# A change to a kernel

A Trainium2 kernel in raw Bass for eight cores. Each change is traced through the code before it is run; then its result is given, and at the end why.

## The inputs

From the reference program:

~~~python
D_MODEL = 1024
BATCH = 4
SEQ = 8192
DEPTH = 2
A_WIDTH = D_MODEL // 2
CONV_WIDTH = 3
B_WIDTH = D_MODEL // 2
POOL_WINDOWS = (2, 4, 8, 16)
B_GROUPS = len(POOL_WINDOWS)
B_GROUP_DIM = B_WIDTH // B_GROUPS
EVEN_IN = 4 * A_WIDTH + 2 * B_WIDTH
EVEN_MIX = A_WIDTH + B_WIDTH
C_WIDTH = D_MODEL
C_HEADS = 8
C_HEAD_DIM = C_WIDTH // C_HEADS
CHUNK = 128
ODD_IN = 3 * C_WIDTH
N_EVEN = (DEPTH + 1) // 2
N_ODD = DEPTH // 2
EPS = 1e-6
def setup_inputs(seed: int = 0) -> dict:
    key = jax.random.key(seed)
    ks = jax.random.split(key, 16)
    f32 = jnp.float32
    nrm = lambda k, shape, s: jax.random.normal(k, shape, f32) * s
    return {
        "x": nrm(ks[0], (BATCH, SEQ, D_MODEL), 1.0),
        "pre_norm": 1.0 + nrm(ks[1], (DEPTH, D_MODEL), 0.05),
        "post_norm": 1.0 + nrm(ks[2], (DEPTH, D_MODEL), 0.05),
        "even_w_in": nrm(ks[3], (N_EVEN, D_MODEL, EVEN_IN), D_MODEL ** -0.5),
        "even_conv_w": nrm(ks[4], (N_EVEN, CONV_WIDTH, A_WIDTH), CONV_WIDTH ** -0.5),
        "even_pool_w": nrm(ks[5], (N_EVEN, B_GROUPS, B_GROUP_DIM, B_GROUP_DIM), B_GROUP_DIM ** -0.5),
        "even_pool_scale": 1.0 + nrm(ks[6], (N_EVEN, B_WIDTH), 0.1),
        "even_w_out": nrm(ks[7], (N_EVEN, EVEN_MIX, D_MODEL), EVEN_MIX ** -0.5),
        "odd_w_in": nrm(ks[8], (N_ODD, D_MODEL, ODD_IN), D_MODEL ** -0.5),
        "odd_ln_g": 1.0 + nrm(ks[9], (N_ODD, C_WIDTH), 0.05),
        "odd_ln_b": nrm(ks[10], (N_ODD, C_WIDTH), 0.02),
        "odd_w_s": nrm(ks[11], (N_ODD, C_HEADS, CHUNK, CHUNK), CHUNK ** -0.5),
        "odd_b_s": 1.0 + nrm(ks[12], (N_ODD, C_HEADS, CHUNK), 0.1),
        "odd_w_out": nrm(ks[13], (N_ODD, C_WIDTH, D_MODEL), C_WIDTH ** -0.5),
    }
~~~

## The kernel

This version passes the check below. Parts that the changes do not touch are left out, as marked.

~~~python
import numpy as np
import concourse.bass as bass
import concourse.mybir as mybir
from concourse.bass_utils import run_bass_kernel_spmd
from contextlib import ExitStack
F32 = mybir.dt.float32
BF16 = mybir.dt.bfloat16
AF = mybir.ActivationFunctionType
ALU = mybir.AluOpType
NCORES = 8
D = 1024
T = 512
NT = 8
NB = 2 * NT
HAL = 16
EPS = 1e-6
NA = 120
NA2 = 384
RING = 6
def layer_of(k):
    return 0 if k < NT else 1
def _order():
# ... lines 23 to 28 left out
    st += [("w0", 0, n) for n in range(5, 9)]
    for k in range(NB):
        p, n = k - 1, k + 1
        last = n == NB
        def nxt(*kinds):
            return [] if last else [(kind, n, i) for kind, i in kinds]
        def prv(*kinds):
            return [] if p < 0 else [(kind, p, i) for kind, i in kinds]
# ... lines 37 to 41 left out
        if k == 1:
            head += [("ldr", 0, 0), ("ldr", 0, 1)]
        mid1 = prv(("st", 0), ("ldr", 2))
        mid2 = prv(("st", 1), ("ldr", 3))
        mid2 += [("ldr", k, 0), ("ldr", k, 1)] if k >= 1 else []
        if k + 2 < NB:
            mid2 += [("ldp", k + 2, 0), ("ldp", k + 2, 1)] if k >= 1 else []
        mid3 = prv(("st", 2))
# ... lines 50 to 53 left out
        if k == 1:
            head = [("ldr", 0, 0), ("ldr", 0, 1), ("ldp", 2, 0), ("ldp", 2, 1), ("ldp", 2, 2), ("ldp", 2, 3)]
        def out(u):
            return prv(("out", u), ("pvar", u))
# ... lines 58 to 96 left out
        else:
# ... lines 98 to 116 left out
            st += [("S", k, 7), ("H", k, 7), ("yh", k, 7)]
    k = NB - 1
    st += [("out", k - 1, 3), ("pvar", k - 1, 3), ("pst", k - 1, 3), ("st", k - 1, 3), ("ldr", k, 2), ("ldr", k, 3)]
    for u in range(4):
        st += [("out", k, u), ("pvar", k, u), ("pg", k, u), ("pst", k, u), ("st", k, u)]
    return st
ORDER = _order()
def _numbered(kinds):
    return {s: n + 1 for n, s in enumerate(s for s in ORDER if s[0] in kinds)}
def build_nc():
    TOK = NT * T
# ... lines 128 to 145 left out
    with es:
        def sb(name, shape, dtype):
            return es.enter_context(nc.sbuf_tensor(name, shape, dtype))
        def ps(name, shape, dtype):
            return es.enter_context(nc.psum_tensor(name, shape, dtype))
        def sem(name):
            return es.enter_context(nc.semaphore(name))
        Win = sb("Win", [128, 24, 8, 128], BF16)
        Wout0 = sb("Wout0", [128, 8, D], BF16)
        Wv = sb("Wv", [128, 8, D], BF16)
        Wout = [Wout0[:, :, :], Win[:, 16:24, :, :].rearrange("p s k n -> p (s k n)").rearrange(
            "p (k n) -> p k n", k=8)]
        hT = [sb(f"hT{i}", [128, 8, T], BF16) for i in range(2)]
        yT = [sb(f"yT{i}", [128, 8, T], BF16) for i in range(2)]
        hTh = sb("hTh", [128, 8, HAL], BF16)
        ring = [sb(f"ring{i}", [128, D], F32) for i in range(RING)]
        xs = [sb(f"xs{i}", [128, D], BF16) for i in range(4)]
        hbuf = [sb(f"hbuf{j}", [128, 2 + T], F32) for j in range(4)]
        xpbuf = [sb(f"xpbuf{j}", [128, HAL + T], F32) for j in range(4)]
        tmpa = [sb(f"tmpa{i}", [128, T], F32) for i in range(2)]
        tmps = [sb(f"tmps{i}", [128, T], F32) for i in range(2)]
        tmpc = [sb(f"tmpc{i}", [128, T], F32) for i in range(2)]
        tmpz = [sb(f"tmpz{i}", [128, T], F32) for i in range(2)]
        tmpw = [sb(f"tmpw{i}", [128, HAL + T], F32) for i in range(2)]
        tmpv, tmph = tmpa, tmps
        edge = sb("edge", [128, 4 * HAL], F32)
        vbuf = sb("vbuf", [128, 4, D], BF16)
        tmpo = [sb(f"tmpo{i}", [128, D], F32) for i in range(2)]
        gpo = sb("gpo_sb", [128, 2, D], F32)
        cst = sb("cstA", [128, NA], F32)
        cst2 = sb("cst2_sb", [128, NA2], F32)
        onesf = sb("onesf", [128, 128], F32)
        cterm = sb("cterm", [128, 8, 128], F32)
        wsT = sb("wsT_bf", [128, 8, 128], BF16)
        plw = sb("plw_bf", [128, 4, 128], BF16)
        identb = sb("identb", [128, 128], BF16)
        small = sb("small", [128, 346], F32)
        psG = [ps(f"psG{i}", [128, 2 * 512], F32) for i in range(3)]
        psO = ps("psO", [128, D], F32)
        s_cst, s_id, s_wst, s_bsb, s_plw, s_gpo = [
            sem(n) for n in ("cst_in", "ident_in", "wst_in", "bsb_in", "plw_in", "gpo_in")]
        s_ld = [sem(f"ring_in{i}") for i in range(RING)]
        s_st = [sem(f"stored{i}") for i in range(RING)]
        s_w0 = [sem(f"w0_{i}_in") for i in range(12)]
        s_wo = [sem(f"wout{i}_in") for i in range(2)]
        s_wv = sem("wv_in")
        s_wxp = [sem(f"wxp{j}_in") for j in range(4)]
        s_wz = [sem(f"wz{h}_in") for h in range(8)]
        s_ones, s_zero, s_rcnt, s_ident, s_masked, s_rows, s_cterm = [
            sem(n) for n in ("ones_done", "zeroed", "rcnt_done", "ident_done", "masked", "rowsums", "cterm_done")]
        p_tr, p_ch, p_ss, p_fold, p_v, p_sv, p_out = [
            sem(n) for n in ("pe_tr", "pe_chunk", "pe_ss", "pe_fold", "pe_v", "pe_sv", "pe_out")]
        a_table, a_sq, a_xs, a_fold, a_xa, a_za, a_xp, a_zp, a_vn, a_zh, a_po = [
            sem(n) for n in ("act_table", "act_sq", "act_xs", "act_fold", "act_xa", "act_za", "act_xp", "act_zp", "act_vn", "act_zh", "act_po")]
        d_var, d_xs, d_hT, d_halo, d_h, d_g, d_c1, d_c2, d_xh, d_sum, d_pool, d_edge, d_yb, d_bn, d_agg, d_lnv, \
            d_nm, d_sv, d_uz, d_pv, d_to, d_pg, d_tr, d_gm = [
                sem(n) for n in ("dve_var", "dve_xs", "dve_hT", "dve_halo", "dve_h", "dve_g", "dve_c1", "dve_c2",
                                 "dve_xh", "dve_sum", "dve_pool", "dve_edge", "dve_yb", "dve_bn", "dve_agg",
                                 "dve_lnv", "dve_nm", "dve_sv", "dve_uz", "dve_pv", "dve_to", "dve_pg", "dve_tr", "dve_gm")]
        g_r, g_c0, g_ya, g_lr, g_yh, g_pr, g_add = [
            sem(n) for n in ("pool_r", "pool_c0", "pool_ya", "pool_lr", "pool_yh", "pool_pr", "pool_add")]
        block = es.enter_context(nc.Block())
        cwc = lambda j, i: cst[:, 16 + j * 3 + i:17 + j * 3 + i]
        pscl = lambda j: cst[:, 28 + j:29 + j]
        lngc = lambda h: cst[:, 32 + h:33 + h]
        lnbc = lambda h: cst[:, 40 + h:41 + h]
        neghalf = lambda n: cst[:, 112:112 + n]
        rcnt = lambda g: small[:, 282 + g * 16:298 + g * 16]
        identf = cst2[:, 0:128]
        maskv = cst2[:, 128:256]
        blk = cst2[:, 256:384]
        wxp = Wv[:, 4:8, :]
        wm = Wv[:, 0:2, :].rearrange("p k n -> p (k n)").bitcast(F32)
        par = lambda k: max(k, 0) % 2
        col = lambda k, a, b: small[:, par(k) * 140 + a:par(k) * 140 + b]
        c_ss = lambda k, a, b: col(k, a, b)
        c_var = lambda k, a, b: col(k, 16 + a, 16 + b)
        c_r = lambda k, a, b: col(k, 32 + a, 32 + b)
        c_pss = lambda k, u: col(k, 48 + u, 49 + u)
        c_pv = lambda k, u: col(k, 52 + u, 53 + u)
        c_pr = lambda k, u: col(k, 56 + u, 57 + u)
        c_ln = lambda k, u, a, b: col(k, 60 + u * 20 + a, 60 + u * 20 + b)
        nSq, nVar, nPre, nTr, nA, nB, nV, nH, nS, nOut, nSt = [
            _numbered((kind,)) for kind in ("sq", "var", "pre", "tr", "A", "B", "V", "H", "S", "out", "st")]
        realA = {s: n + 1 for n, s in enumerate(s for s in ORDER if s[0] == "A" and s[1] >= 0)}
        realB = {s: n + 1 for n, s in enumerate(s for s in ORDER if s[0] == "B" and s[1] >= 0)}
        nXs = nSq
        vcols = lambda k, j: (0, 1) if k < 0 else (j, j + 1) if k == 0 else (8 * j, 8 * j + 8)
        var_of = lambda k, u: ("var", k, u if k == 0 else u // 2)
        parts = {"A": ("xa", "gc", "za", "gb"), "B": ("xp", "zp"), "fold": ("f0", "f1"), "V": ("v0", "v1"), "H": ("z", "u"),
                 "S": ("s",), "tr": ("t",), "ssum": ("q",), "setup1": ("r0", "r1")}
        units, nCh = [], {}
        for s in ORDER:
            for part in () if s[0] == "tr" and s[1] >= 1 else (("ha",) if s[0] == "A" and s[1] < 0 else ("xp",) if s[0] == "B" and s[1] < 0
                         else parts.get(s[0], ())):
                units.append((s, part))
                if s[0] in ("A", "B", "H"):
                    nCh[s, part] = len(nCh) + 1
        last_chunk = {k: max(n for (s, _), n in nCh.items() if s[1] == k) for k in range(NB)}
        number = {q: n for n, q in enumerate(units)}
        def bank(s, part):
            n = number[s, part] % 6
            return psG[n // 2][:, (n % 2) * 512:(n % 2 + 1) * 512]
        uses = [s for s in ORDER if s[0] in ("ldp", "ldr")]
        use = {s: n for n, s in enumerate(uses)}
        row = lambda kind, k, u: ring[use[kind, k, u] % RING]
        parts_of = lambda s: 4 if s[0] == "ldp" and s[1] >= 1 else 1
        loaded = lambda kind, k, u: (s_ld[use[kind, k, u] % RING], 16 * sum(
            parts_of(uses[n]) for n in range(use[kind, k, u] % RING, use[kind, k, u] + 1, RING)))
        stored, out_of = {}, [0] * RING
        for s in ORDER:
            if s[0] == "st":
                r = use["ldr", s[1], s[2]] % RING
                out_of[r] += 1
                stored[s] = (s_st[r], 16 * out_of[r])
        def pso(k, u):
            return psO[:, :] if k < NB - 1 or u == 3 else psG[u][:, :]
        @block.sync
        def _(e):
            e.dma_start(out=cst[:, :], in_=cst_d[:, :]).then_inc(s_cst, 16)
            e.dma_start(out=cst2[:, :], in_=cst2_d[:, :]).then_inc(s_id, 16)
            def ring_free(s):
                n = use[s] - RING
                if n < 0:
                    return
                kind, k, u = uses[n]
                if kind == "ldp":
                    e.wait_ge(a_xs, nPre["pre", k, u])
                    if k < 1:
                        e.wait_ge(d_xs, nPre["pre", k, u])
                else:
                    e.wait_ge(*stored["st", k, u])
            for s in ORDER:
                kind, k, u = s
                if kind in ("ldp", "ldr"):
                    ti = max(k, 0) % NT
                    rows = HAL if k < 0 else 128
                    src = xh_d if k < 0 else (x_d if layer_of(k) == 0 else x1_d)[ti * T + u * 128:ti * T + u * 128 + 128, :]
                    ring_free(s)
                    if layer_of(k) == 1:
                        e.wait_ge(*stored["st", k - NT, u])
                    if k == 1 and kind == "ldp" and u == 0:
                        e.wait_ge(s_w0[2], 16)
                    if k == 1 and kind == "ldp" and u == 2:
                        e.wait_ge(s_w0[4], 16)
                    if parts_of(s) == 1:
                        e.dma_start(out=row(kind, k, u)[0:rows, :], in_=src).then_inc(loaded(kind, k, u)[0], 16)
                    else:
                        for a in range(4):
                            e.dma_start(out=row(kind, k, u)[32 * a:32 * a + 32, :].rearrange("j (g e) -> j g e", g=4),
                                        in_=src[:, 256 * a:256 * a + 256].rearrange("(g j) e -> j g e", j=32)
                                        ).then_inc(loaded(kind, k, u)[0], 16)
                    if s == ("ldp", 1, 3):
                        e.dma_start(out=gpo[:, :, :], in_=gpo_d.rearrange("p (l d) -> p l d", l=2)).then_inc(s_gpo, 16)
                    if s == ("ldp", 2, 3):
                        e.dma_start(out=wm, in_=wst_d[:, :]).then_inc(s_wst, 16)
                        e.dma_start(out=cterm[:, :, :], in_=bsb_d.rearrange("p (h t) -> p h t", h=8)).then_inc(s_bsb, 16)
                elif kind == "st":
                    ti = k % NT
                    dst = (x1_d if layer_of(k) == 0 else out_d)[ti * T + u * 128:ti * T + u * 128 + 128, :]
                    if k < NB - 1:
                        e.wait_ge(g_add, nOut["out", k, u])
                    else:
                        e.wait_ge(d_to, nOut["out", k, u])
                    e.dma_start(out=dst, in_=row("ldr", k, u)[:, :]).then_inc(stored[s][0], 16)
            for r in range(RING):
                e.wait_ge(s_st[r], 16 * out_of[r])
        @block.tensor
        def _(e):
            def bank_free(s, part):
                n = number[s, part] - 6
                if n >= 0:
                    released(*units[n])
            def released(q, part):
                if part == "ha" or part == "gc":
                    e.wait_ge(d_h, nA[q])
                elif part == "xa":
                    e.wait_ge(a_xa, nA[q])
                elif part == "za":
                    e.wait_ge(a_za, realA[q])
                elif part == "gb":
                    e.wait_ge(d_g, realA[q])
                elif part == "xp":
                    e.wait_ge(a_xp, nB[q])
                elif part == "zp":
                    e.wait_ge(a_zp, realB[q])
                elif part == "f0":
                    e.wait_ge(a_fold, 2 * q[2] + 1)
                elif part == "f1":
                    e.wait_ge(a_fold, 2 * q[2] + 2)
                elif part == "v0":
                    e.wait_ge(a_vn, 2 * nV[q] - 1)
                elif part == "v1":
                    e.wait_ge(a_vn, 2 * nV[q])
                elif part == "z":
                    e.wait_ge(a_zh, nH[q])
                elif part == "u":
                    e.wait_ge(d_uz, nH[q])
                elif part == "s":
                    e.wait_ge(d_sv, nS[q])
                elif part == "t":
                    e.wait_ge(d_hT, nTr[q])
                elif part == "q":
                    e.wait_ge(d_var, nVar["var", q[1], q[2]])
                elif part == "r0":
                    e.wait_ge(s_cterm, 4)
                elif part == "r1":
                    e.wait_ge(s_cterm, 8)
            def chunk(slot, dst, rhs, ready=None):
                for dk in range(8):
                    if ready is not None:
                        rows_ready(ready, dk)
                    i = e.matmul(out=dst, lhsT=Win[:, slot, dk, :], rhs=rhs[:, dk, :], start=(dk == 0), stop=(dk == 7))
                return i
            def rows_ready(k, dk):
                if k > 0:
                    e.wait_ge(d_gm, 8 * (k - 1) + dk + 1)
                elif dk == 0:
                    e.wait_ge(d_hT, nTr["tr", 0, 3])
            e.wait_ge(s_ident, 1)
            for s in ORDER:
                kind, k, j = s
                if kind == "tr" and k < 1:
# ... lines 369 to 444 left out
                elif kind == "out":
                    l = layer_of(k)
                    if k == NB - 1 and j < 3:
                        for b in (2 * j, 2 * j + 1):
                            released(*units[max(n for n in range(len(units)) if n % 6 == b)])
                    elif nOut[s] > 1:
                        e.wait_ge(d_to, nOut["out", NB - 2, 3] if k == NB - 1 else nOut[s] - 1)
                    if l == 0:
                        e.wait_ge(g_ya, realA["A", k, 3])
                        e.wait_ge(d_yb, realB["B", k, 3])
                    else:
                        e.wait_ge(g_yh, nH["H", k, 7])
                    if k in (0, NT):
                        e.wait_ge(s_wo[l], 64)
# ... lines 459 to 465 left out
        def _(e):
            e.wait_ge(s_zero, 1)
            e.activation(out=small[:, 281:282], in_=small[:, 280:281], func=AF.Square).then_inc(a_table, 1)
            for s in ORDER:
# ... lines 470 to 487 left out
                elif kind == "pre":
                    rows = HAL if k < 0 else 128
                    e.wait_ge(g_r, nVar[var_of(k, j)])
                    xi = xs[(nXs["sq", k, j] - 1) % 4]
                    if k >= 1:
# ... lines 493 to 499 left out
                    e.activation(out=xi.rearrange("p (c a i) -> p a c i", c=8, a=4)[0:rows, 0:2],
                                 in_=row("ldp", k, j).rearrange("p (a c i) -> p a c i", a=4, c=8)[0:rows, 0:2],
                                 func=AF.Copy, scale=c_r(k, j, j + 1)[0:rows, :]).then_inc(a_xs, 1)
                elif kind == "fold":
                    for half in range(2):
                        e.wait_ge(p_fold, 2 * j + 1 + half)
                        e.activation(out=Win[:, 6 * j + 4, 4 * half:4 * half + 4, :].rearrange("p k n -> p (k n)"),
                                     in_=bank(s, f"f{half}"), func=AF.Copy).then_inc(a_fold, 1)
                elif kind == "A" and k < 0:
                    e.wait_ge(p_ch, nCh[s, "ha"])
                    if nA[s] > 2:
                        e.wait_ge(d_h, nA[s] - 2)
                    e.activation(out=tmpa[nA[s] % 2][:, 0:2], in_=bank(s, "ha")[:, HAL - 2:HAL],
                                 func=AF.Copy).then_inc(a_xa, 1)
                elif kind == "A":
                    e.wait_ge(p_ch, nCh[s, "xa"])
                    if nA[s] > 2:
                        e.wait_ge(d_h, nA[s] - 2)
                    e.activation(out=tmpa[nA[s] % 2][:, :], in_=bank(s, "xa"), func=AF.Copy).then_inc(a_xa, 1)
                    e.wait_ge(p_ch, nCh[s, "za"])
                    if realA[s] > 2:
                        e.wait_ge(g_ya, realA[s] - 2)
                    e.activation(out=tmps[realA[s] % 2][:, :], in_=bank(s, "za"), func=AF.Silu).then_inc(a_za, 1)
                elif kind == "B" and k < 0:
                    e.wait_ge(p_ch, nCh[s, "xp"])
                    e.activation(out=xpbuf[j][:, 0:HAL], in_=bank(s, "xp")[:, 0:HAL], func=AF.Copy).then_inc(a_xp, 1)
                elif kind == "B":
                    e.wait_ge(p_ch, nCh[s, "xp"])
                    if k > 0:
                        e.wait_ge(d_xh, realB["B", k - 1, j])
                    e.activation(out=xpbuf[j][:, HAL:HAL + T], in_=bank(s, "xp"), func=AF.Copy).then_inc(a_xp, 1)
                    e.wait_ge(p_ch, nCh[s, "zp"])
                    if realB[s] > 2:
                        e.wait_ge(d_yb, realB[s] - 2)
                    e.activation(out=tmpz[realB[s] % 2][:, :], in_=bank(s, "zp"), func=AF.Silu).then_inc(a_zp, 1)
                elif kind == "vn":
                    e.wait_ge(d_nm, nV["V", k, j])
                    if k > NT:
                        e.wait_ge(p_sv, nS["S", k - 1, 7])
                    for eh in range(2):
                        e.activation(out=vbuf[:, j, eh * 512:(eh + 1) * 512], in_=bank(("V", k, j), f"v{eh}"),
                                     func=AF.Identity, bias=c_ln(k, j, 16, 17),
                                     scale=c_ln(k, j, 15, 16)).then_inc(a_vn, 1)
                elif kind == "H":
                    e.wait_ge(p_ch, nCh[s, "z"])
                    if nH[s] > 2:
                        e.wait_ge(g_yh, nH[s] - 2)
                    else:
                        e.wait_ge(g_ya, len(realA))
                    e.activation(out=tmph[nH[s] % 2][:, :], in_=bank(s, "z"), func=AF.Silu).then_inc(a_zh, 1)
                elif kind == "out":
                    e.wait_ge(p_out, nOut[s])
                    if k == NB - 1:
                        e.activation(out=vbuf[:, j, :], in_=pso(k, j), func=AF.Square,
                                     accum_out=c_pss(k, j)).then_inc(a_po, 1)
                        continue
                    if nOut[s] > 2:
                        e.wait_ge(g_add, nOut[s] - 2)
                    e.activation(out=tmpo[nOut[s] % 2][:, :], in_=pso(k, j), func=AF.Square,
                                 accum_out=c_pss(k, j)).then_inc(a_po, 1)
        @block.vector
        def _(e):
            nSum = 0
            e.wait_ge(s_cst, 16)
            e.wait_ge(s_zero, 1)
            e.reciprocal(out=small[:, 282:346], in_=cst[:, 48:112]).then_inc(s_rcnt, 1)
            e.wait_ge(s_id, 16)
            e.tensor_copy(out=identb[:, :], in_=identf).then_inc(s_ident, 1)
            for s in ORDER:
                kind, k, j = s
                l = layer_of(k)
                if kind == "var":
                    lo, hi = vcols(k, j)
                    if k < 1:
                        e.wait_ge(a_sq, nSq["sq", k, hi - 1])
                        src = c_ss(k, lo, hi)
                    else:
                        e.wait_ge(p_ss, 2 * (k - 1) + j + 1)
                        src = bank(("ssum", k, j), "q")[:, 0:8]
                    e.tensor_scalar(out=c_var(k, lo, hi), in0=src, scalar1=1.0 / D, scalar2=EPS, op0=ALU.mult,
                                    op1=ALU.add).then_inc(d_var, 1)
                elif kind == "pre" and k < 1:
                    rows = HAL if k < 0 else 128
                    xi = xs[(nXs["sq", k, j] - 1) % 4]
                    e.wait_ge(g_r, nVar[var_of(k, j)])
                    e.tensor_scalar(out=xi.rearrange("p (c a i) -> p a c i", c=8, a=4)[0:rows, 2:4],
                                    in0=row("ldp", k, j).rearrange("p (a c i) -> p a c i", a=4, c=8)[0:rows, 2:4],
                                    scalar1=c_r(k, j, j + 1)[0:rows, :], scalar2=None, op0=ALU.mult).then_inc(d_xs, 1)
                elif kind == "tr" and k >= 1:
                    e.wait_ge(a_xs, nPre["pre", k, j])
                    if k >= 2 and j == 0:
                        e.wait_ge(p_ch, last_chunk[k - 2])
                    e.transpose(out=hT[par(k)][:, :, j * 128:(j + 1) * 128],
                                in_=xs[(nXs["sq", k, j] - 1) % 4].rearrange("p (c t) -> p c t", c=8)).then_inc(d_tr, 1)
                elif kind == "gm":
                    e.wait_ge(d_tr, 4 * k)
                    for c in range(8):
                        e.tensor_scalar(out=hT[par(k)][:, c, :], in0=hT[par(k)][:, c, :],
                                        scalar1=cst[:, l * 8 + c:l * 8 + c + 1], scalar2=None,
                                        op0=ALU.mult).then_inc(d_gm, 1)
                elif kind == "tr":
                    rows = HAL if k < 0 else 128
                    dst = hTh[:, :, :] if k < 0 else hT[par(k)][:, :, j * 128:j * 128 + rows]
                    e.wait_ge(p_tr, nTr[s])
                    src = bank(s, "t").bitcast(BF16)
                    e.tensor_tensor(out=dst, in0=src.rearrange("p (k t) -> p k t", k=8)[:, :, 0:rows],
                                    in1=cst[:, l * 8:(l + 1) * 8].unsqueeze(2).to_broadcast([128, 8, rows]),
                                    op=ALU.mult).then_inc(d_hT, 1)
                elif kind == "A" and k < 0:
                    e.wait_ge(a_xa, nA[s])
                    e.tensor_tensor(out=hbuf[j][:, 0:2], in0=bank(s, "ha")[:, 2 * HAL - 2:2 * HAL],
                                    in1=tmpa[nA[s] % 2][:, 0:2], op=ALU.mult).then_inc(d_h, 1)
                elif kind == "A":
                    b = realA[s] % 2
                    e.wait_ge(a_xa, nA[s])
                    e.wait_ge(p_ch, nCh[s, "gc"])
                    if k > 0:
                        e.wait_ge(g_c0, realA["A", k - 1, j])
                        e.wait_ge(d_c2, realA["A", k - 1, j])
                        e.wait_ge(d_halo, realA["A", k - 1, j])
# ... lines 620 to 625 left out
                elif kind == "conv":
                    a = ("A", k, j)
                    b = realA[a] % 2
                    e.wait_ge(g_c0, realA[a])
                    e.wait_ge(d_h, nA[a] if k > 0 else max(nA[a], nA["A", -1, j]))
                    e.scalar_tensor_tensor(out=tmpc[b][:, :], in0=hbuf[j][:, 1:1 + T], scalar=cwc(j, 1),
                                           in1=tmpc[b][:, :], op0=ALU.mult, op1=ALU.add).then_inc(d_c1, 1)
                    e.wait_ge(d_c1, realA[a])
                    e.scalar_tensor_tensor(out=tmpc[b][:, :], in0=hbuf[j][:, 2:2 + T], scalar=cwc(j, 2),
                                           in1=tmpc[b][:, :], op0=ALU.mult, op1=ALU.add).then_inc(d_c2, 1)
                    e.tensor_copy(out=hbuf[j][:, 0:2], in_=hbuf[j][:, T:T + 2]).then_inc(d_halo, 1)
                elif kind == "B" and k >= 0:
# ... lines 638 to 644 left out
                    while ws < w:
# ... lines 646 to 649 left out
                        e.tensor_tensor(out=dst[:, lo:hi], in0=src[:, lo:hi], in1=src[:, lo - ws:hi - ws],
                                        op=ALU.add).then_inc(d_sum, 1)
                        nSum += 1
                        src, ws, n = dst, 2 * ws, n + 1
# ... lines 654 to 670 left out
                    if k >= 2:
                        e.wait_ge(p_out, nOut["out", k - 2, 3])
                    e.scalar_tensor_tensor(out=yT[par(k)][:, 4 + j, :], in0=pooled, scalar=pscl(j), in1=tmpz[b][:, :],
                                           op0=ALU.mult, op1=ALU.mult).then_inc(d_yb, 1)
                elif kind == "V":
                    for eh in range(2):
                        e.wait_ge(p_v, 2 * nV[s] - 1 + eh)
                        e.bn_stats(out=c_ln(k, j, eh * 6, eh * 6 + 6), in_=bank(s, f"v{eh}")).then_inc(d_bn, 1)
                    e.wait_ge(d_bn, 2 * nV[s])
                    e.bn_aggr(out=c_ln(k, j, 12, 14), in_=c_ln(k, j, 0, 12)).then_inc(d_agg, 1)
                    e.wait_ge(d_agg, nV[s])
                    e.tensor_scalar(out=c_ln(k, j, 14, 15), in0=c_ln(k, j, 13, 14), scalar1=1.0, scalar2=EPS,
                                    op0=ALU.mult, op1=ALU.add).then_inc(d_lnv, 1)
                elif kind == "vn":
                    e.wait_ge(g_lr, nV["V", k, j])
                    e.scalar_tensor_tensor(out=c_ln(k, j, 16, 17), in0=c_ln(k, j, 12, 13), scalar=-1.0,
                                           in1=c_ln(k, j, 15, 16), op0=ALU.mult, op1=ALU.mult).then_inc(d_nm, 1)
                elif kind == "H":
                    b = nH[s] % 2
                    e.wait_ge(p_ch, nCh[s, "u"])
                    e.wait_ge(a_zh, nH[s])
                    e.tensor_tensor(out=tmph[b][:, :], in0=bank(s, "u"), in1=tmph[b][:, :],
                                    op=ALU.mult).then_inc(d_uz, 1)
                elif kind == "S":
                    b = nS[s] % 2
                    e.wait_ge(p_sv, nS[s])
                    if nS[s] == 1:
                        e.wait_ge(s_cterm, 8)
                    if nS[s] > 2:
                        e.wait_ge(g_yh, nS[s] - 2)
                    e.scalar_tensor_tensor(out=tmpv[b][:, :].rearrange("p (c t) -> p c t", c=4),
                                           in0=bank(s, "s").rearrange("p (c t) -> p c t", c=4), scalar=lngc(j),
                                           in1=cterm[:, j, :].unsqueeze(1).to_broadcast([128, 4, 128]), op0=ALU.mult,
                                           op1=ALU.add).then_inc(d_sv, 1)
                elif kind == "mask":
                    wmh = wm.rearrange("p (h t) -> p h t", h=8)
                    e.wait_ge(s_wst, 16)
                    e.tensor_tensor(out=wmh, in0=wmh, in1=maskv.unsqueeze(1).to_broadcast([128, 8, 128]),
                                    op=ALU.mult).then_inc(s_masked, 1)
                    e.wait_ge(s_masked, 1)
                    e.tensor_copy(out=wsT[:, :, :], in_=wmh).then_inc(s_masked, 1)
                elif kind == "setup2":
                    e.wait_ge(s_bsb, 16)
                    for h in range(8):
                        e.wait_ge(s_rows, 1 + h // 4)
                        rs = bank(("setup1", 2, 0), f"r{h // 4}")
                        e.scalar_tensor_tensor(out=cterm[:, h, :], in0=rs[:, (h % 4) * 128:(h % 4 + 1) * 128],
                                               scalar=lnbc(h), in1=cterm[:, h, :], op0=ALU.mult,
                                               op1=ALU.add).then_inc(s_cterm, 1)
                elif kind == "pvar":
                    n = nOut["out", k, j]
                    e.wait_ge(a_po, n)
                    e.tensor_scalar(out=c_pv(k, j), in0=c_pss(k, j), scalar1=1.0 / D, scalar2=EPS, op0=ALU.mult,
                                    op1=ALU.add).then_inc(d_pv, 1)
                elif kind == "pg":
                    n = nOut["out", k, j]
                    e.wait_ge(a_po, n)
                    if j < 2:
                        e.wait_ge(g_add, n - 2)
                    else:
                        e.wait_ge(d_to, n - 2)
                    e.tensor_tensor(out=tmpo[n % 2][:, :], in0=pso(k, j), in1=gpo[:, l, :],
                                    op=ALU.mult).then_inc(d_pg, 1)
                elif kind == "pst" and k == NB - 1:
                    n = nOut["out", k, j]
                    x_in = row("ldr", k, j)
                    e.wait_ge(*loaded("ldr", k, j))
                    e.wait_ge(d_pg, j + 1)
                    e.wait_ge(g_pr, n)
                    e.scalar_tensor_tensor(out=x_in[:, :], in0=tmpo[n % 2][:, :], scalar=c_pr(k, j), in1=x_in[:, :],
                                           op0=ALU.mult, op1=ALU.add).then_inc(d_to, 1)
                elif kind == "pst":
                    n = nOut["out", k, j]
                    e.wait_ge(g_pr, n)
                    if n == 1:
                        e.wait_ge(s_gpo, 16)
                    e.scalar_tensor_tensor(out=tmpo[n % 2][:, :], in0=pso(k, j), scalar=c_pr(k, j), in1=gpo[:, l, :],
                                           op0=ALU.mult, op1=ALU.mult).then_inc(d_to, 1)
        @block.gpsimd
        def _(e):
            e.memset(ap=small[:, 0:282], constant=0.0).then_inc(s_zero, 1)
            for s in ORDER:
                kind, k, j = s
                if kind == "w0":
                    n = j // 3 * 5 + 2 * (j % 3)
                    if j % 3 == 2:
                        e.dma_start(out=wxp[:, j // 3, :], in_=wxp_d[j // 3, :, :]).then_inc(s_wxp[j // 3], 16)
                        e.dma_start(out=Win[:, 2 * j + 1, :, :], in_=win0_d[n, :, :, :]).then_inc(s_w0[j], 16)
                    else:
                        e.dma_start(out=Win[:, 2 * j:2 * j + 2, :, :], in_=win0_d[n:n + 2, :, :, :].rearrange(
                            "s p k n -> p s k n")).then_inc(s_w0[j], 16)
                elif kind == "plw":
                    e.dma_start(out=plw[:, :, :], in_=plw_d[:, :, :]).then_inc(s_plw, 16)
                    e.memset(ap=onesf[:, :], constant=1.0).then_inc(s_ones, 1)
                elif kind == "var":
                    if k < 0:
                        e.wait_ge(s_cst, 16)
                    lo, hi = vcols(k, j)
                    e.wait_ge(d_var, nVar[s])
                    e.tensor_tensor(out=c_r(k, lo, hi), in0=c_var(k, lo, hi), in1=neghalf(hi - lo),
                                    op=ALU.pow).then_inc(g_r, 1)
                elif kind == "A" and k >= 0:
                    b = realA[s] % 2
                    e.wait_ge(d_h, nA[s] if k > 0 else max(nA[s], nA["A", -1, j]))
                    if realA[s] > 2:
                        e.wait_ge(g_ya, realA[s] - 2)
                    e.tensor_scalar(out=tmpc[b][:, :], in0=hbuf[j][:, 0:T], scalar1=cwc(j, 0), scalar2=0.0,
                                    op0=ALU.mult, op1=ALU.add).then_inc(g_c0, 1)
                elif kind == "conv":
                    n = realA["A", k, j]
                    e.wait_ge(d_c2, n)
                    e.wait_ge(d_g, n)
                    if k >= 2:
                        e.wait_ge(p_out, nOut["out", k - 2, 3])
                    e.tensor_tensor(out=yT[par(k)][:, j, :], in0=tmpc[n % 2][:, :], in1=tmps[n % 2][:, :],
                                    op=ALU.mult).then_inc(g_ya, 1)
                elif kind == "V":
                    e.wait_ge(d_lnv, nV[s])
                    e.tensor_tensor(out=c_ln(k, j, 15, 16), in0=c_ln(k, j, 14, 15), in1=neghalf(1),
                                    op=ALU.pow).then_inc(g_lr, 1)
                elif kind == "yh":
                    n = nH["H", k, j]
                    e.wait_ge(d_sv, n)
                    e.wait_ge(d_uz, n)
                    e.wait_ge(p_out, nOut["out", k - 2, 3])
                    e.tensor_tensor(out=yT[par(k)][:, j, :], in0=tmpv[n % 2][:, :], in1=tmph[n % 2][:, :],
                                    op=ALU.mult).then_inc(g_yh, 1)
                elif kind == "pvar":
                    n = nOut["out", k, j]
                    e.wait_ge(d_pv, n)
                    e.tensor_tensor(out=c_pr(k, j), in0=c_pv(k, j), in1=neghalf(1), op=ALU.pow).then_inc(g_pr, 1)
                elif kind == "pst" and k < NB - 1:
                    n = nOut["out", k, j]
                    x_in = row("ldr", k, j)
                    e.wait_ge(*loaded("ldr", k, j))
                    e.wait_ge(d_to, n)
                    e.tensor_tensor(out=x_in[:, :], in0=x_in[:, :], in1=tmpo[n % 2][:, :], op=ALU.add).then_inc(g_add, 1)
                elif kind == "wout0":
                    for q in range(4):
                        e.dma_start(out=Wout0[:, 2 * q:2 * q + 2, :],
                                    in_=wout_d[0][q * 256:(q + 1) * 256, :].rearrange(
                                        "(k p) n -> p k n", p=128)).then_inc(s_wo[0], 16)
                elif kind == "wv":
                    e.wait_ge(s_masked, 2)
                    e.wait_ge(s_rows, 2)
                    e.wait_ge(p_fold, 8)
                    for q in range(4):
                        e.dma_start(out=Wv[:, 2 * q:2 * q + 2, :],
                                    in_=winv_d[q * 256:(q + 1) * 256, :].rearrange(
                                        "(k p) n -> p k n", p=128)).then_inc(s_wv, 16)
                elif kind == "wuz":
                    q = ("A", k, j // 3) if j % 3 < 2 else ("B", k, j // 3)
                    e.wait_ge(p_ch, nCh[q, parts[q[0]][(2 * j + 1) % 6 % 4]])
                    e.dma_start(out=Win[:, 2 * j:2 * j + 2, :, :], in_=winz_d[2 * j:2 * j + 2, :, :, :].rearrange(
                        "s p k n -> p s k n")).then_inc(s_wz[j], 16)
                elif kind == "wout1":
                    e.wait_ge(p_ch, nCh[("B", NT - 1, 3), "zp"])
                    for q in range(4):
                        e.dma_start(out=Wout[1][:, 2 * q:2 * q + 2, :],
                                    in_=wout_d[1][q * 256:(q + 1) * 256, :].rearrange(
                                        "(k p) n -> p k n", p=128)).then_inc(s_wo[1], 16)
    return nc
def _host_consts(core, pre_norm, post_norm, conv_w, pool_scale, ln_g, ln_b):
    c = np.zeros((128, NA), np.float32)
    for l in range(2):
        c[:, l * 8:(l + 1) * 8] = pre_norm[l][PLACES].reshape(8, 128).T
    c[:, 16:28] = conv_w.reshape(3, 4, 128).transpose(2, 1, 0).reshape(128, 12)
    c[:, 28:32] = pool_scale.reshape(4, 128).T
    c[:, 32:40] = ln_g.reshape(8, 128).T
    c[:, 40:48] = ln_b.reshape(8, 128).T
    pos = np.arange(16)
    for g, w in enumerate((2, 4, 8, 16)):
        cnt = np.minimum(pos + 1, w) if core % 2 == 0 else np.full(16, w)
        c[:, 48 + g * 16:48 + (g + 1) * 16] = cnt.astype(np.float32)[None, :]
    c[:, 112:120] = -0.5
    return c
def _host_consts2():
    c = np.zeros((128, NA2), np.float32)
    c[:, 0:128] = np.eye(128, dtype=np.float32)
    s = np.arange(128)
    c[:, 128:256] = (s[:, None] <= s[None, :]).astype(np.float32)
    c[:, 256:384] = (s[:, None] % 32 == s[None, :] % 32).astype(np.float32)
    return c
def _chunks(w, order):
    c = w.reshape(8, 128, w.shape[1] // 128, 128).transpose(2, 1, 0, 3)
    return np.ascontiguousarray(c[order])
PLACES = np.arange(D).reshape(4, 8, 32).transpose(1, 0, 2).reshape(D)
_NC_CACHE = {}
def kernel(**inputs):
    a = {k: np.ascontiguousarray(np.asarray(v, dtype=np.float32)) for k, v in inputs.items()}
    xf = a["x"].reshape(-1, D)
    if "nc" not in _NC_CACHE:
        _NC_CACHE["nc"] = build_nc()
    nc = _NC_CACHE["nc"]
    TOK = NT * T
# ... lines 866 to 895 left out
~~~

## The check

Each version is built for the chip and then run in the instruction-level simulator with its race detector on. The run must end, and the outputs must be finite and agree with the reference within bounds. A version can fail by a data race, a semaphore race, a deadlock, NaN or inf, wrong values, a read of memory that it has not written, or a refusal by the build. The simulator fills memory that was never written with NaN and refuses most reads of bytes that still belong to an earlier tile.

## Change 1, to the kernel above

~~~diff
--- before.py
+++ after.py
@@ -304,7 +304,7 @@
                     ti = k % NT
                     dst = (x1_d if layer_of(k) == 0 else out_d)[ti * T + u * 128:ti * T + u * 128 + 128, :]
                     if k < NB - 1:
-                        e.wait_ge(g_add, nOut["out", k, u])
+                        e.wait_ge(g_add, 16 * nOut["out", k, u])
                     else:
                         e.wait_ge(d_to, nOut["out", k, u])
                     e.dma_start(out=dst, in_=row("ldr", k, u)[:, :]).then_inc(stored[s][0], 16)
@@ -554,7 +554,7 @@
                                      accum_out=c_pss(k, j)).then_inc(a_po, 1)
                         continue
                     if nOut[s] > 2:
-                        e.wait_ge(g_add, nOut[s] - 2)
+                        e.wait_ge(g_add, 16 * (nOut[s] - 2))
                     e.activation(out=tmpo[nOut[s] % 2][:, :], in_=pso(k, j), func=AF.Square,
                                  accum_out=c_pss(k, j)).then_inc(a_po, 1)
         @block.vector
@@ -726,7 +726,7 @@
                     n = nOut["out", k, j]
                     e.wait_ge(a_po, n)
                     if j < 2:
-                        e.wait_ge(g_add, n - 2)
+                        e.wait_ge(g_add, 16 * (n - 2))
                     else:
                         e.wait_ge(d_to, n - 2)
                     e.tensor_tensor(out=tmpo[n % 2][:, :], in0=pso(k, j), in1=gpo[:, l, :],
@@ -804,7 +804,7 @@
                     x_in = row("ldr", k, j)
                     e.wait_ge(*loaded("ldr", k, j))
                     e.wait_ge(d_to, n)
-                    e.tensor_tensor(out=x_in[:, :], in0=x_in[:, :], in1=tmpo[n % 2][:, :], op=ALU.add).then_inc(g_add, 1)
+                    e.dma_start(out=x_in[:, :], in_=tmpo[n % 2][:, :], accum_op=ALU.add).then_inc(g_add, 16)
                 elif kind == "wout0":
                     for q in range(4):
                         e.dma_start(out=Wout0[:, 2 * q:2 * q + 2, :],
~~~

### Trace

1. Hunks in order.
 - Sync "st": the wait on `g_add` before a store of a ring row is scaled by 16.
 - Scalar "out": the wait on `g_add` before `tmpo[nOut[s] % 2]` is overwritten is scaled by 16.
 - Vector "pg" with `j < 2`: the same scaling; it touches `tmpo` in the last block.
 - GpSimd "pst": the SBUF add into the ring row becomes an accumulating DMA from `tmpo[n % 2]` into `x_in`, and its increment on `g_add` grows from 1 to 16.

2. Is the new operation legal? It is issued on `e` inside `@block.gpsimd`, with F32 `[128, D]` SBUF on both sides. The Trainium skill's DMA page ties accumulation to the software descriptor path, which GpSimd issues, so the engine is right. No PSUM is touched, and each destination element is named once. No buffer is added, so space is unchanged. Nothing here refuses it.

3. Are the operands ready? `e.wait_ge(*loaded("ldr", k, j))` covers the row's load and `e.wait_ge(d_to, n)` covers DVE's write of `tmpo[n % 2]`. Both precede the issue on the Pool queue. The accumulate's read and write of `x_in` begin after them, so this closes.

4. Do the thresholds still reach their values? "pst" with `k < NB - 1` runs for 15 blocks of 4 rows, n = 1 to 60, so `g_add` ends at 960. Store n waits for 16n, the last being 960. ACT waits 16(n-2): n = 3 gives 16, n = 60 gives 928. "pg" has n = 61 and 62, hence 944 and 960. All are reachable and the printed consumers are scaled consistently. No printed wait forms a new cycle.

5. Does 16n mean that accumulate n has landed? Previously each increment came from a Pool instruction, one step apiece, in FIFO order. Now Pool only issues the transfer and goes on. The DMA page says that two transfers in flight on one semaphore can together fill a count, and that transfers through one queue are not completion-ordered. The question is whether accumulate n+1 can be issued before accumulate n has finished.

6. First trip, block 0, u = 0 and 1 (n = 1, 2).
 - Accumulate 1 is issued after `d_to >= 1` and its row load.
 - Accumulate 2 needs `d_to >= 2`. DVE's "pst" for n = 2 waits `g_pr >= 2`, which needs `d_pv >= 2`, then `a_po >= 2`.
 - ACT's "out" for n = 2 has `if nOut[s] > 2` false, so it waits only on `p_out`.
 - PE's "out" for n = 2 waits `d_to >= 1`, DVE's product, not the accumulate.
 - The row wait: `("ldr", 0, 0), ("ldr", 0, 1)` stand together in `head` for k == 1, both before `prv(("st", 0), ("ldr", 2))`. Thus the load of row 1 does not follow store 0.
 No printed line makes accumulate 2 wait for accumulate 1.

7. So both may be in flight while SP waits `g_add >= 16` for store 0. Sixteen can be fifteen engine increments from accumulate 1 and one from accumulate 2. The store could then read partitions of `row("ldr", 0, 0)` that have not been added. The wait can be met by different increments.

8. Middle trip, n = 9 and 10 (k = 2, u = 0 and 1). ACT's "out" for n = 10 waits `g_add >= 128`, which covers the first eight accumulates at most and says nothing of the ninth. The loads of rows 0 and 1 are again issued together, `[("ldr", k, 0), ("ldr", k, 1)]`. Store 9's wait of 144 can therefore mix accumulates 9 and 10. For u = 2, `("ldr", 2)` is queued behind `("st", 0)`, so SP's wait separates some pairs, but u = 0 and 1 stay unseparated.

9. Buffer reuse follows the same doubt. ACT for n = 3 overwrites `tmpo[1]` after `g_add >= 16`, intended to show that accumulate 1 has read `tmpo[1]`; part of that 16 may come from accumulate 2. In the last block, "pg" n = 61 waits 944 while accumulate 60 may be in flight beside 59. This is the same fault on a second buffer.

10. Left-out lines: the exact placement of "pst" in `_order` is not printed. Pool's issue order alone cannot close the gap, since a DMA is complete only at its semaphore and Pool nowhere waits on `g_add` in the printed lines.

11. Weighing: legality, operand readiness and thresholds hold. The fault is one semaphore shared by accumulates that can overlap, first at n = 1 and 2. The ambiguity follows from ordering rather than timing, so a race detector should report it on the semaphore; unsafe access to the ring row or `tmpo` is its consequence and ranks second. The forecast is a semaphore race, with some chance that the simulator treats same-queue completions as ordered and lets it through.

Verdict before the run: it fails with a semaphore race (chance of passing: 17 in 100).

### Result

The version failed with a semaphore race.

~~~text
SemaphoreRace: Pool (I-10167) increments semaphore 200:pool_add from 16 to 32 and is not ordered after SP (I-106)'s wait for it >= 16, which can be met by Pool (I-10156) (incremented it to 16) and also by this update: on hardware the wait may pass after either.
~~~

## Trying a fix

Steps 6 and 7 found it. I-10156 is accumulate 1, I-10167 accumulate 2, and SP's I-106 is store 0's wait on `g_add`. The repair must order each increment after the preceding one; a Pool wait before the issue does so for SP, ACT and "pg" alike.

~~~diff
--- before.py
+++ after.py
@@ -805,4 +805,6 @@
                     e.wait_ge(*loaded("ldr", k, j))
                     e.wait_ge(d_to, n)
+                    if n > 1:
+                        e.wait_ge(g_add, 16 * (n - 1))
                     e.dma_start(out=x_in[:, :], in_=tmpo[n % 2][:, :], accum_op=ALU.add).then_inc(g_add, 16)
                 elif kind == "wout0":
~~~

Accumulate n is issued only after `g_add` reaches 16(n-1), so its increment follows every increment that a wait for 16(n-1) counts, and 16n means the first n transfers landed. The awaited transfers are already issued, and need nothing later from Pool, so no cycle forms; totals stay 960 and no space is added. What remains is a dependence in left-out lines on the former Pool add, or a value fault that the race hid. Chance of passing: 90 in 100.

The patched version passed the check.

The run confirms that the wait before each accumulate, from n = 2 on, clears the race and brings no deadlock; the patched version was not run on a chip. It cures the fault but adds more order than needed: accumulates into different ring rows can no longer overlap, and Pool holds its later work behind the wait. The cause's "must order each increment" is too strong: one semaphore per ring slot would also do.

## Why change 1 failed

The rule behind the message, which reports the missing order: if one increment can meet a wait, another must not be able to meet it too, unless that other is ordered after the wait or after the increments that the wait counted. Before the change the count rose by one per in-order Pool instruction, which kept the increments apart.

The values could come out wrong on hardware: the DMA page reports stale reads on trn2 when two DMAs in flight shared one semaphore. That was not run for this kernel.

The trace in hindsight. Steps 5 to 7 decided it, and they hold. The recounts hold too: 15 blocks of 4 give 60 accumulates and a final 960; n = 60 waits 928; n = 61 and 62 wait 944 and 960; n = 10 waits 128.

The result settles the doubt left in step 11, since the detector does not treat these two increments as ordered. Steps 6 and 8 rest partly on `_order`, which is only partly printed. The second hazard, in step 9, is reuse of `tmpo` under the same count. In the patched version accumulates land one after another, so a count of 16(n-2) does show that accumulate n-2 has read its buffer, for ACT and for "pg".

To carry over. When a compute instruction that raised a shared counter by one becomes a DMA raising it by 16, check whether two of those DMAs can be in flight together; scaling the thresholds does not tell their increments apart. Where they can, and nothing orders the later increment after the wait or after the increments that the wait counted, give each slot its own semaphore or add an ordering wait.
